# A change to a kernel

A Trainium2 kernel in raw Bass. Each change is traced through the code before it is run; then its result is given, and at the end why.

## The inputs

From the reference program:

~~~python
D_MODEL = 1024
BATCH = 1
SEQ = 512
DEPTH = 2
DEC_BATCH = 8
DEC_SEQ = 1
PAST_LEN = 2048
PAGE_SIZE = 128
N_MIXERS = 2
N_MLA_LAYERS = (DEPTH + 1) // 2
N_POOL_LAYERS = DEPTH // 2
EPS = 1e-6
N_HEADS = 8
QK_NOPE_DIM = 128
QK_ROPE_DIM = 64
V_HEAD_DIM = 128
Q_LORA_RANK = 384
KV_LORA_RANK = 256
CACHE_ROW = KV_LORA_RANK + QK_ROPE_DIM
ROPE_THETA = 10000.0
ATTN_SCALE = (QK_NOPE_DIM + QK_ROPE_DIM) ** -0.5
Q_BLOCK = 128
POOL_WINDOWS = (2, 4, 8, 16)
POOL_GROUPS = len(POOL_WINDOWS)
POOL_GROUP_DIM = D_MODEL // POOL_GROUPS
POOL_STATE_LEN = max(POOL_WINDOWS) - 1
PEER_HEADS = 8
PEER_N_KEYS = 128
PEER_N_EXPERTS = PEER_N_KEYS * PEER_N_KEYS
PEER_TOPK = 16
PEER_QUERY_DIM = 256
PEER_HALF = PEER_QUERY_DIM // 2
PEER_BLOCK = 128
PAGE_POOL_NUM = 5
PAGE_POOL_DEN = 4
kernel_name = 'hybrid_mla_pool_peer_adaln_step'
~~~

The reference program's inputs, by name, type and shape:

~~~text
x_prompt: float32 [1, 512, 1024]
x_sample: float32 [8, 1, 1024]
c_prompt: float32 [1, 1024]
c_sample: float32 [8, 1024]
cache_mla: float32 [1, 160, 128, 320]
state_pool: float32 [1, 8, 15, 1024]
page_table: int32 [8, 16]
norm_mix: float32 [2, 1024]
norm_ffn: float32 [2, 1024]
w_ada: float32 [2, 1024, 6144]
b_ada: float32 [2, 6144]
w_mla_in: float32 [1, 1024, 704]
g_q_lat: float32 [1, 384]
g_kv_lat: float32 [1, 256]
w_uq: float32 [1, 384, 1536]
w_uk: float32 [1, 256, 8, 128]
w_uv: float32 [1, 256, 8, 128]
g_qn_nope: float32 [1, 128]
g_qn_rope: float32 [1, 64]
g_kn_nope: float32 [1, 128]
g_kn_rope: float32 [1, 64]
w_mla_out: float32 [1, 1024, 1024]
w_pool: float32 [1, 4, 256, 256]
pool_scale: float32 [1, 1024]
w_peer_q: float32 [2, 1024, 2048]
peer_subkeys: float32 [2, 8, 2, 128, 128]
peer_u: float32 [2, 16384, 1024]
peer_v: float32 [2, 16384, 1024]
~~~

## The kernel

This version passes the check below. Parts that the changes do not touch are left out, as marked.

~~~python
from contextlib import ExitStack
import numpy as np
import concourse.bass as bass
from concourse import mybir
F32 = mybir.dt.float32
U32 = mybir.dt.uint32
I32 = mybir.dt.int32
ALU = mybir.AluOpType
ACT = mybir.ActivationFunctionType
AX_X = mybir.AxisListType.X
P = 128
D = 1024
DC = D // P
SEQ = 512
NT = SEQ // P
NS = 8
NC = NS + 1
PAST = 2048
PAGE = 128
NPG = PAST // PAGE
DEPTH = 2
EPS = 1e-6
NH = 8
NOPE, ROPE, VD = 128, 64, 128
QH = NOPE + ROPE
QL, KL = 384, 256
QLC, KLC = QL // P, KL // P
ROW = KL + ROPE
# ... lines 29 to 31 left out
GD = D // 4
STATE = 15
PH = 8
NK = 128
TOPK = 16
PEER_HALF = 128
NQ = PH * 2
KK = PH * TOPK
# ... lines 40 to 42 left out
ADA = 6 * D
def shape_constants():
    inv = (10000.0 ** (-np.arange(0, ROPE, 2) / ROPE)).astype(np.float32)
    pos = np.concatenate([np.arange(SEQ), np.full(NS, PAST)]).astype(np.float32)
# ... lines 47 to 59 left out
    band = np.zeros((P, 4, 4, P), np.float32)
# ... lines 61 to 69 left out
def decoder_step(nc, T, O):
    ctx = ExitStack()
    with ctx:
# ... lines 73 to 75 left out
        def sem(name):
            if name not in sems:
                sems[name] = ctx.enter_context(nc.semaphore(name))
            return sems[name]
        ada_rows = nc.dram_tensor("ada_rows", (DEPTH, NC, ADA), F32, kind="Internal").ap()
        W = 11904
        x_tok = sb("x_tok", [P, NT + 1, D])
        big = sb("big", [P, 16384])
        ring = sb("ring", [P, 8, D])
        mod_mix = sb("mod_mix", [P, 3, D])
        mod_smp = sb("mod_smp", [P, 3, D])
        hT = sb("hT", [P, DC * P])
        hbuf = sb("hbuf", [P, 3, D])
        work = sb("work", [P, W])
        small = sb("small", [P, 3 * P + NS + 2 * TOPK])
        tiny = sb("tiny", [P, 64])
        newton = sb("newton", [P, 48])
        ones = sb("ones", [P, P])
        ident = small[:, 0:P]
# ... lines 95 to 99 left out
        pos = [0]
        def region(base, size, total):
            o = pos[0]
            pos[0] += size
            assert pos[0] <= total, (pos[0], total)
# ... lines 105 to 112 stand in the diff
        w_out = ring[:, :, :]
        pos[0] = 0
        knT = region(work, NH * SEQ, W).rearrange("p (h n) -> p h n", h=NH)
        krT = region(work, SEQ, W)
        rows = region(work, (NT + 1) * ROW, W).rearrange("p (t n) -> p t n", t=NT + 1)
        latT = region(work, KLC * P, W).rearrange("p (c n) -> p c n", c=KLC)
# ... lines 119 to 124 left out
        ctxT = region(work, KLC * P, W)
        rot = sb("rot", [P, 2, ROPE])
        spare = mod_smp[:, :, :].rearrange("p m n -> p (m n)")
        gain_all = spare[:, 0:ZW + QH + NOPE]
        sq = spare[:, ZW + QH + NOPE:ZW + QH + NOPE + NH * QH]
        ks = hbuf[:, 1, :]
# ... lines 131 to 146 stand in the diff
        cact = hbuf[:, 2, 0:DC * NC].rearrange("p (c n) -> p c n", c=DC)
        def ada_bias(l):
            return work[0:NC, 0:ADA] if l == 0 else ring[0:NC, 0:6, :].rearrange("p a n -> p (a n)")
        q_abs = keep[:, 0:128].rearrange("p (c m) -> p c m", c=KLC)
        q_rot = keep[0:ROPE, 128:192]
        s_own = keep[0:1, 192:256]
        pages = sb("pages", [1, NS * NPG], mybir.dt.int32)
        pos[0] = 0
        mod_ffn = region(work, 3 * D, W).rearrange("p (m n) -> p m n", m=3)
        keysT = region(work, NQ * NK, W)
        shared = region(work, 5 * 2 * NK + 2 * D, W)
        q_tok, qT, sco, cand, hits = (shared[:, i * 2 * NK:(i + 1) * 2 * NK] for i in range(5))
        gain, mixed = shared[:, 10 * NK:10 * NK + D], shared[:, 10 * NK + D:10 * NK + 2 * D]
# ... lines 160 to 168 left out
        expert = [region(work, KK, W) for _ in range(2)]
        gate = [region(work, KK, W) for _ in range(2)]
        turn = region(work, 2 * GRP, W).bitcast(U32).rearrange("p (b j) -> p b j", b=2)
        dots = region(work, GRP, W)
        acts = region(work, GRP, W)
        wts = region(work, GRP, W)
        diag = region(work, GRP * P, W).rearrange("p (j n) -> p j n", j=GRP)
# ... lines 176 to 186 stand in the diff
        STEPS = KK // GRP
        SSTEPS = PH // GRP
        before = [0]
        for _, t in units:
            before.append(before[-1] + (STEPS if t < NT else SSTEPS))
        FREE = 2 * GRP
        ybank = lambda u: pb[4 + u % 2 * 2:6 + u % 2 * 2]
# ... lines 194 to 196 left out
        class Turns:
            def __init__(self, eng, own):
                self.eng, self.own, self.n, self.given = eng, own, {}, {}
            def next(self, name, unit=1, times=1):
                self.n[name] = self.n.get(name, 0) + unit * times
                self.eng.wait_ge(sem(name), self.n[name])
            def done(self, ins, name=None):
                name = name or self.own
                self.given[name] = self.given.get(name, 0) + 1
                ins.then_inc(sem(name), 1)
# ... lines 207 to 213 stand in the diff
        def _(sp):
            w = Turns(sp, "sp")
            def ld(dst, src, name):
                sp.dma_start(dst, src).then_inc(sem(name), 16)
            ld(small[:, :], T["small"], "consts_in")
            ld(hbuf[:, 0, 0:DC * NC].rearrange("p (c n) -> p c n", c=DC), T["cT"].rearrange("(c p) n -> p c n", p=P), "c_in")
            ld(pages[:, :], T["page_table"].rearrange("(a s) g -> a (s g)", a=1), "table_in")
# ... lines 221 to 226 left out
            for l in range(DEPTH):
                for j in range(ADA // 512):
                    i = l * (ADA // 512) + j
                    if i >= 4:
                        sp.wait_ge(sem("ada_ps"), i - 3)
# ... lines 232 to 237 left out
                    if i >= 2:
                        sp.wait_ge(sem("ada_row"), i - 1)
                        store_ada(i - 2)
            for i in (2 * ADA // 512 - 2, 2 * ADA // 512 - 1):
                sp.wait_ge(sem("ada_row"), i + 1)
                store_ada(i)
            for j in range(2):
                sp.wait_ge(sem(f"ada_out{j}"), 16 * (ADA // 512))
            def mods(dst, l, first, who, n, norm, gain_=hT):
                for m, k in ((0, 1), (1, 0), (2, 2)):
                    cols = slice((first + k) * D, (first + k + 1) * D)
                    src = ada_rows[l, NC - 1, cols].partition_broadcast(n) if who == "prompt" else ada_rows[l, 0:NS, cols]
                    ld(dst[0:n, m, :], src, "mods_in")
                ld(gain_[0:n, :], norm.partition_broadcast(n), "mods_in")
            sp.wait_ge(sem("ada_ps"), 2 * ADA // 512)
# ... lines 253 to 259 left out
            sp.wait_ge(sem("ada_row"), 2 * ADA // 512)
# ... lines 261 to 266 left out
            for n_, t in enumerate(mla_order):
# ... lines 268 to 274 left out
                else:
                    ld(O["rows_s"].rearrange("l b s n -> (l b s) n"), rows[0:NS, NT, :], "rows_out")
                    w.next("own_ready")
                    ld(own_dram, tiny[0:NS, 40:48], "own_out")
            w.next("qk_norm")
            for t in range(NT):
                w.next("x_mixed")
            sp.wait_ge(sem("rows_out"), 16 * (NT + 1))
            sp.wait_ge(sem("own_out"), 16)
            ld(s_own, own_dram.rearrange("(a s) h -> a (s h)", a=1), "own_in")
# ... lines 285 to 324 stand in the diff
                        ld(O["y_p"][0, (t - 1) * P:t * P, :], x_tok[:, t - 1, :], "y_out")
            w.next("x_routed")
            ld(O["y_s"].rearrange("b s d -> (b s) d"), x_tok[0:NS, NT, :], "y_out")
            sp.wait_ge(sem("y_out"), 16 * (NT + 1))
        @block.tensor
        def _(pe):
            w = Turns(pe, "pe")
            mm = pe.matmul
# ... lines 333 to 349 left out
            for i, t in enumerate(mla_order):
# ... lines 351 to 378 left out
                if t < NT:
# ... lines 380 to 416 left out
                    last.then_inc(sem("mix_ps"), 1)
                else:
                    for h in range(NH):
                        pe.transpose(pb[6][:, h * NS:(h + 1) * NS], q3[:, h, 0:NOPE], ident[0:n, 0:n])
                        last = pe.transpose(pb[7][0:ROPE, h * NS:(h + 1) * NS], q3[:, h, NOPE:QH], ident[0:n, 0:n])
                    last.then_inc(sem("qkT_ps"), 1)
                    w.next("qkT_ready")
                    for c in range(KLC):
                        for h in range(NH):
                            last = mm(pb[2][:, (c * NH + h) * NS:(c * NH + h + 1) * NS], w_ukT[:, h, c * P:(c + 1) * P],
                                      qnT[:, h * NS:(h + 1) * NS], start=True, stop=True)
# ... lines 428 to 472 stand in the diff
                              start=(c == 0), stop=(c == KLC - 1))
            last.then_inc(sem("o_ps"), 1)
            w.next("o_ready")
            for b in range(2):
                for h in range(NH):
                    last = mm(pb[6 + b][0:NS, :], oT_s[:, h * NS:(h + 1) * NS], w_out[:, h, b * 512:(b + 1) * 512],
                              start=(h == 0), stop=(h == NH - 1))
            last.then_inc(sem("mix_ps"), 1)
            def pool(t):
# ... lines 482 to 508 stand in the diff
                t = units[v][1]
                n = tokens(t)
                w.next("h_ready")
                for c in range(DC):
                    k = c if n == NS else c % 4
                    last = pe.transpose(pb[3 if c // 4 or n == NS else 0][:, k * n:k * n + n], hbuf[0:n, v % 3, c * P:(c + 1) * P],
                                        ident[0:n, 0:n])
                last.then_inc(sem("peer_hT_ps"), 1)
            def queries(v, h, first=False):
                n = tokens(units[v][1])
# ... lines 519 to 525 stand in the diff
                              start=(c == 0), stop=(c == DC - 1))
                last.then_inc(sem("q_ps"), 1)
            def queries_T(v, h):
                n = tokens(units[v][1])
                pe.wait_ge(sem("q_ready"), first_head(v, h) + 1)
                if n == NS:
                    pe.sem_inc(sem("wait_done"), 1)
# ... lines 533 to 542 left out
            def expert_turn(u, k):
                n = tokens(units[u][1])
                for j in range(GRP):
                    pe.wait_ge(sem("diag_set"), k * GRP + (before[u] * GRP + GRP + j + 1))
                    pe.wait_ge(sem(f"v_in{j}"), k * 16 + (before[u] + 1) * 16)
                    for half in range(2):
                        last = mm(ybank(u)[half][0:n, :], diag[:, j, 0:n], ring[:, GRP + j, half * 512:(half + 1) * 512],
                                  start=False, stop=False, skip_group_check=True)
                    last.then_inc(sem("v_used"), 1)
            def open_y(u):
                n = tokens(units[u][1])
# ... lines 554 to 564 stand in the diff
                    for k in range(4):
                        if u is not None:
                            expert_turn(u, h * 4 + k)
                        if not last:
                            (lambda: queries(v, h + 1), lambda: queries_T(v, h + 1), lambda: key_scores(v, h + 1), lambda: None)[k]()
                        elif nxt is not None:
# ... lines 571 to 575 left out
                head(PH - 1, True)
                if u is not None:
                    close_y(u)
                if nxt is not None:
                    key_scores(nxt, 0)
            pe.sem_inc(sem("v_used"), FREE)
# ... lines 582 to 589 stand in the diff
                    key_scores(u, 0)
                    route(u, None, u + 1)
                if t < NT:
                    route(u + 1, u, u + 2 if t + 2 <= NT else None)
                else:
                    w.next("route_done")
                    for half in range(2):
# ... lines 597 to 605 left out
        def _(act):
            w = Turns(act, "act_step")
            def copy(out, in_, name=None):
                w.done(act.activation(out, in_, ACT.Copy), name)
# ... lines 610 to 618 left out
            for t in mla_order:
# ... lines 620 to 654 left out
                for h in range(NH):
# ... lines 656 to 658 left out
                    copy(pT[:, 0:keys], pb[2][:, 0:keys], "pT_ready")
                    w.next("cT_ps")
                    copy(ctxT[:, :], pb[3][:, 0:256], "cT_ready")
                w.next("o_ps")
# ... lines 663 to 685 stand in the diff
                n = tokens(units[v][1])
                w.next("peer_hT_ps")
                if n == P:
                    copy(hT[:, 0:512], pb[0][:, :])
                    copy(hT[:, 512:1024], pb[3][:, :], "peer_hT_ready")
                else:
                    copy(hT[:, 0:DC * NS], pb[3][:, 0:DC * NS], "peer_hT_ready")
            def copy_queries(v, h):
                n = tokens(units[v][1])
                act.wait_ge(sem("q_ps"), first_head(v, h) + 1)
                act.activation(q_tok[0:n, :], pb[0][0:n, 0:2 * NK], ACT.Copy).then_inc(sem("q_ready"), 1)
# ... lines 697 to 700 left out
            def copy_scores(v, h):
# ... lines 702 to 704 left out
                act.activation(sco[0:n, :], pb[2][0:n, 0:2 * NK], ACT.Copy).then_inc(sem("sco_ready"), 1)
# ... lines 706 to 719 left out
            def route(v, u, nxt):
# ... lines 721 to 730 left out
                with act.Fori(0, PH - 1) as h:
                    head(h, False)
                head(PH - 1, True)
                if nxt is not None:
                    copy_scores(nxt, 0)
            for u, (l, t) in enumerate(units):
                if t == 0:
# ... lines 738 to 748 stand in the diff
                    copy_scores(u, 0)
                    route(u, None, u + 1)
                if t < NT:
                    route(u + 1, u, u + 2 if t + 2 <= NT else None)
                else:
                    w.next("lane_ps")
                    for half in range(2):
# ... lines 756 to 759 left out
        def _(pool):
            nc.gpsimd.memset(ones[:, :], 1.0).then_inc(sem("ones_set"), 1)
            for u, (l, t) in enumerate(units):
                pool.wait_ge(sem("expert_set"), u + 1)
                if u == 0:
                    pool.wait_ge(sem("mix_ps"), NT + 1)
                with pool.Fori(0, (before[u + 1] - before[u]) // 2) as r:
                    for half in range(2):
                        base = before[u] + half
                        pool.wait_ge(sem("u_used"), r * 2 * GRP + (base * GRP + GRP))
                        pool.sem_inc(sem("slot_turn"), 1)
                        pool.wait_ge(sem("v_used"), r * 2 * GRP + (base * GRP + GRP))
                        pool.sem_inc(sem("slot_turn"), 1)
                        src = expert[u % 2].bitcast(U32) if t < NT else e_lane
                        pool.tensor_copy(turn[:, half, :], src[:, bass.ds(r * 2 * GRP + half * GRP, GRP)]).then_inc(sem("turn_set"), 1)
                        pool.wait_ge(sem("turn_set"), r * 2 + (base + 1))
                        pool.sem_inc(sem("slot_turn"), 1)
                        for kind, table, used in (("u", T["peer_u"].rearrange("l e d -> (l e) d"), "u_used"),
                                                  ("v", T["peer_v"].rearrange("l e d -> (l e) d"), "v_used")):
                            for j in range(GRP):
                                pool.wait_ge(sem(used), r * 2 * GRP + (base * GRP + GRP + j + 1))
                                pool.sem_inc(sem("slot_turn"), 1)
# ... lines 782 to 785 left out
        def _(dve):
            w = Turns(dve, "dve_step")
            d = w.done
            tt, ts, stt = dve.tensor_tensor, dve.tensor_scalar, dve.scalar_tensor_tensor
# ... lines 790 to 794 left out
            for i in range(2 * ADA // 512):
# ... lines 796 to 800 left out
                d(tt(mod_mix[0:NC, 0, i % 2 * 512:(i % 2 + 1) * 512], pb[i % 2][0:NC, :], bias[:, j * 512:(j + 1) * 512], ALU.add), "ada_row")
            def inverse_root(y, v, t, link):
                link(ts(y.bitcast(I32), v.bitcast(I32), -0.5, float(0x5F3759DF), ALU.mult, ALU.add))
                for _ in range(3):
                    link(tt(t, y, y, ALU.mult))
                    link(stt(t, t, -0.5, v, ALU.mult, ALU.mult))
# ... lines 807 to 813 stand in the diff
                inverse_root(tiny[0:n, 2:3], tiny[0:n, 1:2], newton[0:n, 0:1], d)
                d(stt(hb[0:n, :], xt[0:n, :], tiny[0:n, 2:3], m[0:n, 0, :], ALU.mult, ALU.mult))
                d(tt(hb[0:n, :], hb[0:n, :], m[0:n, 1, :], ALU.add), "h_ready")
            def add_mixed(t, gate_, name="x_mixed", banks=None, tmp=hT):
                n = tokens(t)
                for b, bank in enumerate(banks or pb[6:8]):
                    part = slice(b * 512, (b + 1) * 512)
                    d(tt(tmp[0:n, part], bank[0:n, :], gate_[0:n, part], ALU.mult))
                    d(tt(x_tok[0:n, t, part], x_tok[0:n, t, part], tmp[0:n, part], ALU.add), name if b else None)
# ... lines 823 to 828 left out
            def rotate(out1, out2, m1, m2):
                half = ROPE // 2
                d(tt(out1, m1[..., 0:half], m2[..., half:ROPE], ALU.subtract))
                return tt(out2, m2[..., 0:half], m1[..., half:ROPE], ALU.add)
            for i, t in enumerate(mla_order):
# ... lines 834 to 892 left out
                for h in range(NH):
                    if h + 1 < NH:
                        row_max(h + 1)
                    w.next("p_ready")
                    d(dve.reciprocal(tiny[:, 61:62], tiny[:, 58 + h % 2:59 + h % 2]))
                    d(ts(probs[:, h % 2, 0:keys], probs[:, h % 2, 0:keys], tiny[:, 61:62], None, ALU.mult), "p_norm")
# ... lines 899 to 910 stand in the diff
                        ins.then_inc(sem("smp_step"), 1)
                        dve.wait_ge(sem("smp_step"), r * LINKS + at[0])
# ... lines 913 to 943 stand in the diff
            LINKS_HEAD = 26
            def rank(v, h, last, nxt):
                l, t = units[v]
                n = tokens(t)
                G = first_head(v, h)
                at = [0]
                def e(ins, name=None):
                    if name is None:
                        at[0] += 1
                        ins.then_inc(sem("head_step"), 1)
                        dve.wait_ge(sem("head_step"), G * LINKS_HEAD + at[0])
                    else:
                        ins.then_inc(sem(name), 1)
                        dve.wait_ge(sem(name), G + (2 if name == "sides_done" else 1))
                def link(ins):
                    e(ins)
                    dve.sem_inc(sem("link_done"), 1)
                def topk(src, rest, v8, i8):
                    dve.sem_inc(sem("link_done"), 1)
# ... lines 963 to 1000 left out
            def expert_turn(u, k):
                t = units[u][1]
                hb = hbuf[:, u % 3, :] if t < NT else hbuf[:, (u + 1) % 3, :]
# ... lines 1004 to 1011 left out
                dve.sem_inc(sem("dots_set"), 1)
                dve.wait_ge(sem("acts_set"), k + (before[u] + 2))
                dve.wait_ge(sem("diag_set"), k * GRP + (before[u] * GRP + GRP))
                tt(wts[:, :], acts[:, :], g_all[:, bass.ds(k * GRP, GRP)], ALU.mult).then_inc(sem("wts_set"), 1)
            def route(v, u, nxt):
# ... lines 1017 to 1024 left out
                if units[v][1] < NT:
                    dve.sem_inc(sem("expert_set"), 1)
                else:
                    dve.sem_inc(sem("route_done"), 1)
            dve.sem_inc(sem("u_used"), FREE)
            dve.sem_inc(sem("acts_set"), 1)
            dve.sem_inc(sem("diag_set"), GRP)
            dve.sem_inc(sem("sides_done"), 1)
# ... lines 1033 to 1055 stand in the diff
                else:
                    w.next("lane_ps")
                    pick = lane_pick[:, :].rearrange("p (a h k) -> p a h k", a=2, h=PH)
                    d(tt(pick, pb[2][:, 0:2 * KK].rearrange("p (a h k) -> p a h k", a=2, h=PH), lane.unsqueeze(1).unsqueeze(1).to_broadcast([P, 2, PH, TOPK]), ALU.mult))
                    d(dve.tensor_reduce(g_lane[:, :], pick[:, 1], AX_X, ALU.add))
                    d(dve.tensor_reduce(e_pick[:, :], pick[:, 0], AX_X, ALU.add))
                    d(ts(e_lane[:, :], e_pick[:, :], 1.0, None, ALU.mult), "expert_set")
# ... lines 1063 to 1072 left out
def kernel(**inputs):
# ... lines 1074 to 1082 left out
    arrays, T, O = {}, {}, {}
    for name, a in host.items():
        arrays["in_" + name] = a
        T[name] = nc.dram_tensor("in_" + name, a.shape, mybir.dt.from_np(a.dtype), kind="ExternalInput").ap()
    for name, shape in _OUTS:
        O[name] = nc.dram_tensor("out_" + name, shape, F32, kind="ExternalOutput").ap()
# ... lines 1089 to 1091 left out
~~~

## The check

Each version is built for the chip and then run in the instruction-level simulator with its race detector on. The run must end, and the outputs must be finite and agree with the reference within bounds. A version can fail by a data race, a semaphore race, a deadlock, NaN or inf, wrong values, a read of memory that it has not written, or a refusal by the build. The simulator fills memory that was never written with NaN and refuses most reads of bytes that still belong to an earlier tile.

## Change 1, to the kernel above

~~~diff
--- before.py
+++ after.py
@@ -105,8 +105,10 @@
             return base[:, o:o + size]
         w_in = region(big, DC * ZW, 16384).rearrange("p (c n) -> p c n", c=DC)
         w_uq = region(big, QLC * NH * QH, 16384).rearrange("p (c n) -> p c n", c=QLC)
+        w_uk_at = pos[0]
         w_uk = region(big, KLC * NH * NOPE, 16384).rearrange("p (c n) -> p c n", c=KLC)
         w_uv = region(big, KLC * NH * VD, 16384).rearrange("p (c n) -> p c n", c=KLC)
+        w_ukT_at = pos[0]
         w_ukT = region(big, NH * KL, 16384).rearrange("p (h n) -> p h n", h=NH)
         w_q = big[:, :].rearrange("p (c n) -> p c n", c=DC)
         w_ada = big[:, :].rearrange("p (s c n) -> p s c n", s=4, c=DC)
@@ -131,16 +133,19 @@
         oT = hbuf[:, 2, :]
         probs = hT[:, :].rearrange("p (b n) -> p b n", b=2)
         pos[0] = 0
-        cached = region(work, (NPG + 1) * ROW, W).rearrange("p (g n) -> p g n", g=NPG + 1)
-        cachedT = region(work, 2 * 3 * P, W).rearrange("p (b n) -> p b n", b=2)
-        ksq = region(work, 2 * D, W).rearrange("p (b n) -> p b n", b=2)
-        kss = region(work, NPG * NH, W)
-        krn = region(work, NPG * NH, W)
-        krt = region(work, NPG * NH, W)
-        sc_s = region(work, (NPG + 1) * NH, W).rearrange("p (g h) -> p g h", g=NPG + 1)
-        ps_s = region(work, (NPG + 1) * NH, W).rearrange("p (g h) -> p g h", g=NPG + 1)
-        ctx_s = region(work, KLC * NH * NS, W).rearrange("p (c h s) -> p c h s", c=KLC, h=NH)
-        oT_s = region(work, NH * NS, W)
+        cached = region(work, 2 * (NPG + 1) * ROW, W).rearrange("p (b g n) -> p b g n", b=2, g=NPG + 1)
+        after_mix = mod_mix[:, :, :].rearrange("p m n -> p (m n)")
+        pos[0] = 0
+        cachedT = region(after_mix, 2 * 3 * P, 3 * D).rearrange("p (b n) -> p b n", b=2)
+        kss = region(after_mix, NPG * NH, 3 * D)
+        krn = region(after_mix, NPG * NH, 3 * D)
+        krt = region(after_mix, NPG * NH, 3 * D)
+        sc_s = region(after_mix, (NPG + 1) * NH, 3 * D).rearrange("p (g h) -> p g h", g=NPG + 1)
+        ps_s = region(after_mix, (NPG + 1) * NH, 3 * D).rearrange("p (g h) -> p g h", g=NPG + 1)
+        ctx_s = region(after_mix, KLC * NH * NS, 3 * D).rearrange("p (c h s) -> p c h s", c=KLC, h=NH)
+        oT_s = region(after_mix, NH * NS, 3 * D)
+        ksq = hbuf[:, 0:2, :]
+        PGRP = 4
         keep = sb("keep", [P, 256])
         own_dram = nc.dram_tensor("own_scores", (NS, NH), F32, kind="Internal").ap()
         zero = causal
@@ -176,11 +181,11 @@
         e_lane = region(work, PH, W).bitcast(U32)
         g_lane = region(work, PH, W)
         e_pick = region(work, PH, W)
-        lane_pick = region(work, 2 * KK, W)
-        band, dT = shared[:, 0:16 * P], shared[:, 16 * P:16 * P + D]
-        state = mod_smp[:, 0, :]
-        pool_gain = mod_smp[:, 1, :]
-        w_pool = big[:, 0:DC * GD].rearrange("p (c n) -> p c n", c=DC)
+        lane_pick = cand
+        w_pool = region(work, DC * GD, W).rearrange("p (c n) -> p c n", c=DC)
+        dT = [shared[:, 0:D], mixed]
+        band = ring[:, 0:2, :].rearrange("p a n -> p (a n)")
+        pool_gain, state = ring[:, 2, :], ring[:, 3, :]
         pb = [ctx.enter_context(nc.psum_tensor(f"bank{i}", [P, 512], F32)) for i in range(8)]
         units = [(l, t) for l in range(DEPTH) for t in range(NT + 1)]
         tokens = lambda t: P if t < NT else NS
@@ -207,7 +212,7 @@
                 self.eng.wait_ge(sem(name), self.given[name])
         for name in ("x_in", "consts_in", "c_in", "b_in", "table_in", "mix_w_in", "out_w_in", "gains_in", "rot_in",
                      "mods_in", "keys_in", "query_w_in", "pool_in", "state_in", "rows_out", "own_out", "own_in",
-                     "y_out", "state_out", "dve_step", "act_step", "idx_read", "slot_turn"):
+                     "y_out", "state_out", "dve_step", "act_step", "idx_read", "slot_turn", "pool_w_in", "smp_mods_in", "link_done", "wait_done", "head_step", "smp_step"):
             sem(name)
         block = ctx.enter_context(nc.Block())
         @block.sync
@@ -285,40 +290,57 @@
             w.next("smp_clear")
             ld(mod_smp[0:NS, 2, :], ada_rows[0, 0:NS, 2 * D:3 * D], "mods_in")
             w.next("table_in", 16)
-            sp.sem_inc(sem("cached_free"), 1)
-            with sp.Fori(0, NS) as r:
-                sp.wait_ge(sem("cached_free"), r + 1)
+            def load_pages(r, b):
                 for g in range(NPG):
                     page = sp.value_load(pages[0:1, bass.ds(r * NPG + g, 1)], min_val=0, max_val=T["cache_mla"].shape[1] - 1)
-                    ld(cached[:, g, :], T["cache_mla"][0, bass.ds(page, 1)].rearrange("a p n -> (a p) n"), f"page_in{g}")
-                ld(cached[0:1, NPG, 0:KL], O["rows_s"][0, bass.ds(r, 1), 0, 0:KL], f"page_in{NPG}")
+                    ld(cached[:, b, g, :], T["cache_mla"][0, bass.ds(page, 1)].rearrange("a p n -> (a p) n"), f"page_in{g // PGRP}_{b}")
+                ld(cached[0:1, b, NPG, 0:KL], O["rows_s"][0, bass.ds(r, 1), 0, 0:KL], f"page_in{NPG // PGRP}_{b}")
+            def query_weights(l, chunks):
+                for c in chunks:
+                    ld(w_q[:, c, :], T["w_peer_q"][l, c * P:(c + 1) * P, :], "query_w_in")
+            load_pages(0, 0)
+            load_pages(1, 1)
+            free_chunks = [c for c in range(DC) if (c + 1) * PH * 2 * NK <= w_uk_at or c * PH * 2 * NK >= w_ukT_at]
+            query_weights(0, free_chunks)
+            with sp.Fori(0, NS // 2 - 1) as r:
+                for b in range(2):
+                    sp.wait_ge(sem("ctx_ps"), r * 2 + (b + 1))
+                    load_pages(r * 2 + (2 + b), b)
             w.next("x_mixed")
             for l in range(DEPTH):
                 if l:
+                    w.next("mods_set")
+                    w.next("route_done")
+                    ld(keysT, T["subkeysT"][l], "keys_in")
+                    query_weights(l, range(DC))
                     w.next("x_routed")
-                    ld(w_pool, T["w_pool"][0].rearrange("g (a p) n -> p (g a) n", p=P), "pool_in")
+                    ld(pool_gain, T["pool_scale"][0].partition_broadcast(P), "pool_in")
                     ld(band.rearrange("p (k n) -> p k n", k=16), T["band"].rearrange("p (k n) -> p k n", k=16), "pool_in")
-                    mods(mod_mix, 1, 0, "prompt", P, T["norm_mix"][1])
-                    ld(pool_gain, T["pool_scale"][0].partition_broadcast(P), "pool_in")
-                    w.next("mods_set")
+                    for m, k in ((0, 1), (1, 0), (2, 2)):
+                        ld(mod_smp[0:NS, m, :], ada_rows[l, 0:NS, k * D:(k + 1) * D], "smp_mods_in")
+                    ld(state[0:NS * STATE], T["state_pool"].rearrange("l b r d -> (l b r) d"), "state_in")
+                    ld(O["pst_s"][0, :, 0:STATE - 1, :], T["state_pool"][0, :, 1:STATE, :], "state_out")
+                    w.next("smp_mods_set")
+                    mods(mod_ffn, l, 3, "prompt", P, T["norm_ffn"][l], gain)
                     for t in range(NT):
                         w.next("x_mixed")
-                    ld(O["pst_p"][0, 0], hbuf[P - STATE:P, (NT - 1) % 2, :], "state_out")
-                    mods(mod_mix, 1, 0, "sample", NS, T["norm_mix"][1])
-                    w.next("mods_set")
-                    ld(state[0:NS * STATE], T["state_pool"].rearrange("l b r d -> (l b r) d"), "state_in")
-                    ld(O["pst_s"][0, :, 0:STATE - 1, :], T["state_pool"][0, :, 1:STATE, :], "state_out")
+                    ld(O["pst_p"][0, 0], hbuf[P - STATE:P, (NT - 1) % 3, :], "state_out")
                     w.next("x_mixed")
-                    ld(O["pst_s"][0, :, STATE - 1, :], hbuf[0:NS, NT % 2, :], "state_out")
-                ld(w_q, T["w_peer_q"][l].rearrange("(c p) n -> p c n", p=P), "query_w_in")
-                ld(keysT, T["subkeysT"][l], "keys_in")
-                mods(mod_ffn, l, 3, "prompt", P, T["norm_ffn"][l], gain)
+                    ld(O["pst_s"][0, :, STATE - 1, :], hbuf[0:NS, NT % 3, :], "state_out")
+                else:
+                    mods(mod_ffn, l, 3, "prompt", P, T["norm_ffn"][l], gain)
+                    ld(keysT, T["subkeysT"][l], "keys_in")
+                    query_weights(l, [c for c in range(DC) if c not in free_chunks])
                 for m, k in ((0, 1), (1, 0), (2, 2)):
                     ld(mod_smp[0:NS, m, :], ada_rows[l, 0:NS, (3 + k) * D:(4 + k) * D], "smp_mods_in")
                 w.next("mods_set")
                 if l:
                     sp.wait_ge(sem("state_out"), 48)
                     sp.sem_inc(sem("hbuf_free"), 1)
+                else:
+                    w.next("smp_mods_set")
+                    ld(w_pool, T["w_pool"][0].rearrange("g (a p) n -> p (g a) n", p=P), "pool_w_in")
+                    mods(mod_mix, 1, 0, "prompt", P, T["norm_mix"][1], gain)
                 for t in range(1, NT + 1):
                     w.next("x_routed")
                     if l:
@@ -428,45 +450,62 @@
                     last.then_inc(sem("qa_ps"), 1)
             w.next("smp_clear")
             w.next("ones_set")
-            with pe.Fori(0, NS) as r:
-                def turn_page(g):
-                    pe.wait_ge(sem(f"page_in{g}"), r * 16 + 16)
-                    for c in range(KLC):
-                        pe.transpose(pb[6 + g % 2][:, c * P:(c + 1) * P], cached[:, g, c * P:(c + 1) * P], ident)
-                    pe.transpose(pb[6 + g % 2][0:ROPE, 2 * P:3 * P], cached[:, g, KL:ROW], ident).then_inc(sem("page_ps"), 1)
-                turn_page(0)
+            def turn_page(r, b, g):
+                if g % PGRP == 0:
+                    pe.wait_ge(sem(f"page_in{g // PGRP}_{b}"), (r - b) * (16 * PGRP // 2) + 16 * PGRP)
+                for c in range(KLC):
+                    pe.transpose(pb[6 + g % 2][:, c * P:(c + 1) * P], cached[:, b, g, c * P:(c + 1) * P], ident)
+                pe.transpose(pb[6 + g % 2][0:ROPE, 2 * P:3 * P], cached[:, b, g, KL:ROW], ident).then_inc(sem("page_ps"), 1)
+            def spread_max(r, b):
+                pe.wait_ge(sem("s_max"), r + 1)
+                pe.transpose(pb[4 + b][0:NH, 0:P], tiny[:, 0:NH], ident).then_inc(sem("max_ps"), 1)
+            def spread_max2(r, b):
+                pe.wait_ge(sem("max_diag"), r + 1)
+                mm(pb[4 + b][:, P:P + NH], ones[0:NH, :], tiny[0:NH, 16:16 + NH], start=True, stop=True).then_inc(sem("maxb_ps"), 1)
+            def context(r, b):
+                pe.wait_ge(sem("p_sum"), r + 1)
+                mm(pb[4 + b][:, 144:144 + NH], ones[:, :], tiny[:, 24:24 + NH], start=True, stop=True)
+                pe.wait_ge(sem(f"page_in{NPG // PGRP}_{b}"), (r - b) * 8 + 16)
+                for c in range(KLC):
+                    for g in range(NPG + 1):
+                        last = mm(pb[4 + b][:, 160 + c * NH:160 + (c + 1) * NH], cached[:, b, g, c * P:(c + 1) * P], ps_s[:, g, :],
+                                  start=(g == 0), stop=(g == NPG))
+                last.then_inc(sem("ctx_ps"), 1)
+            def sequence(r, b, last_one):
                 for g in range(NPG):
                     if g + 1 < NPG:
-                        turn_page(g + 1)
-                    pe.wait_ge(sem("pageT"), r * NPG + g + 1)
-                    b = g % 2
+                        turn_page(r, b, g + 1)
+                    elif not last_one:
+                        turn_page(r + 1, 1 - b, 0)
+                    pe.wait_ge(sem("pageT"), r * NPG + (g + 1))
+                    if g == 0 and not (isinstance(r, int) and r == 0):
+                        pe.wait_ge(sem("ctx_ready"), r)
+                    h = g % 2
+                    at = g * 16
                     for c in range(KLC):
-                        mm(pb[4][:, g * 16:g * 16 + 8], cachedT[:, b, c * P:(c + 1) * P], q_abs[:, c, bass.ds(r * NH, NH)],
+                        mm(pb[4 + b][:, at:at + 8], cachedT[:, h, c * P:(c + 1) * P], q_abs[:, c, bass.ds(r * NH, NH)],
                            start=(c == 0), stop=(c == KLC - 1), skip_group_check=True)
-                    mm(pb[4][:, g * 16 + 8:g * 16 + 16], cachedT[0:ROPE, b, 2 * P:3 * P], q_rot[:, bass.ds(r * NH, NH)],
+                    mm(pb[4 + b][:, at + 8:at + 16], cachedT[0:ROPE, h, 2 * P:3 * P], q_rot[:, bass.ds(r * NH, NH)],
                        start=True, stop=True, skip_group_check=True)
-                    if g >= 2:
-                        pe.wait_ge(sem("k_squares"), r * NPG + g - 1)
+                    if not (isinstance(r, int) and r == 0 and g < 2):
+                        pe.wait_ge(sem("k_squares"), r * NPG + (g - 1))
                     for half in range(2):
                         for c in range(KLC):
-                            last = mm(pb[2 * b + half][:, :], cachedT[:, b, c * P:(c + 1) * P], w_uk[:, c, half * 512:(half + 1) * 512],
+                            last = mm(pb[2 * h + half][:, :], cachedT[:, h, c * P:(c + 1) * P], w_uk[:, c, half * 512:(half + 1) * 512],
                                       start=(c == 0), stop=(c == KLC - 1))
                     last.then_inc(sem("kk_ps"), 1)
-                pe.wait_ge(sem("s_max"), r + 1)
-                pe.transpose(pb[5][0:NH, 0:P], tiny[:, 0:NH], ident).then_inc(sem("max_ps"), 1)
-                pe.wait_ge(sem("max_diag"), r + 1)
-                mm(pb[5][:, P:P + NH], ones[0:NH, :], tiny[0:NH, 16:16 + NH], start=True, stop=True).then_inc(sem("maxb_ps"), 1)
-                pe.wait_ge(sem("p_sum"), r + 1)
-                mm(pb[5][:, 144:144 + NH], ones[:, :], tiny[:, 24:24 + NH], start=True, stop=True)
-                pe.wait_ge(sem(f"page_in{NPG}"), r * 16 + 16)
-                for c in range(KLC):
-                    for g in range(NPG + 1):
-                        last = mm(pb[5][:, 160 + c * NH:160 + (c + 1) * NH], cached[:, g, c * P:(c + 1) * P], ps_s[:, g, :],
-                                  start=(g == 0), stop=(g == NPG))
-                last.then_inc(sem("ctx_ps"), 1)
-                pe.wait_ge(sem("ctx_ps"), r + 1)
-                pe.sem_inc(sem("cached_free"), 1)
-            pe.wait_ge(sem("ctx_ready"), NS)
+                    if g in tail_steps and not (isinstance(r, int) and r == 0):
+                        tail_steps[g](r - 1, 1 - b)
+            tail_steps = {3: spread_max, 5: spread_max2, 9: context}
+            turn_page(0, 0, 0)
+            sequence(0, 0, False)
+            with pe.Fori(0, NS // 2 - 1) as i:
+                sequence(i * 2 + 1, 1, False)
+                sequence(i * 2 + 2, 0, False)
+            sequence(NS - 1, 1, True)
+            for step in tail_steps.values():
+                step(NS - 1, 1)
+            pe.wait_ge(sem("ctx_ready"), NS + 1)
             for h in range(NH):
                 for c in range(KLC):
                     last = mm(pb[0][:, h * NS:(h + 1) * NS], w_uv[:, c, h * VD:(h + 1) * VD], ctx_s[:, c, h, :],
@@ -482,27 +521,30 @@
                 n = tokens(t)
                 w.next("h_ready")
                 if t == 0:
-                    w.next("pool_in", 16, 3)
+                    w.next("pool_w_in", 16)
+                    w.next("pool_in", 16, 2)
                 if t == NT:
                     w.next("state_in", 16)
-                hb = hbuf[:, t % 2, :]
+                hb = hbuf[:, t % 3, :]
                 bd = band.rearrange("p (k g n) -> p k g n", k=4, g=4)
                 for c in range(DC):
-                    out = pb[c // 4 if n == P else 0][:, (c % 4 if n == P else c) * n:(c % 4 if n == P else c) * n + n]
+                    out = pb[t % 2 * 2 + (c // 4 if n == P else 0)][:, (c % 4 if n == P else c) * n:(c % 4 if n == P else c) * n + n]
                     ch = slice(c * P, (c + 1) * P)
                     if t == NT:
                         mm(out, state[0:NS * STATE, ch], bd[0:NS * STATE, 3, c // 2, 0:NS], start=True, stop=False)
                         last = mm(out, hb[0:NS, ch], bd[0:NS, 3, c // 2, NS:2 * NS], start=False, stop=True)
                     else:
                         if t:
-                            mm(out, hbuf[:, (t - 1) % 2, ch], bd[:, 2, c // 2, :], start=True, stop=False)
+                            mm(out, hbuf[:, (t - 1) % 3, ch], bd[:, 2, c // 2, :], start=True, stop=False)
                         last = mm(out, hb[:, ch], bd[:, min(t, 1), c // 2, :], start=(t == 0), stop=True)
                 last.then_inc(sem("dT_ps"), 1)
+            def pool_map(t):
+                n = tokens(t)
                 w.next("dT_ready")
                 for g in range(4):
                     for a in range(2):
                         c = 2 * g + a
-                        last = mm(pb[6 + g // 2][0:n, g % 2 * GD:(g % 2 + 1) * GD], dT[:, c * n:(c + 1) * n], w_pool[:, c, :],
+                        last = mm(pb[4 + t % 2 * 2 + g // 2][0:n, g % 2 * GD:(g % 2 + 1) * GD], dT[t % 2][:, c * n:(c + 1) * n], w_pool[:, c, :],
                                   start=(a == 0), stop=(a == 1))
                 last.then_inc(sem("mix_ps"), 1)
             def hidden_T(v):
@@ -519,7 +561,7 @@
                 if first:
                     w.next("peer_hT_ready")
                     if units[v][1] == 0:
-                        w.next("query_w_in", 16)
+                        w.next("query_w_in", 16, DC)
                         w.next("keys_in", 16)
                 for c in range(DC):
                     last = mm(pb[0][0:n, 0:2 * NK], hT[:, c * n:(c + 1) * n], w_q[:, c, bass.ds(h * 2 * NK, 2 * NK)],
@@ -554,11 +596,11 @@
                 if u >= 2:
                     pe.wait_ge(sem("x_routed"), u - 1)
                 for half in range(2):
-                    mm(ybank(u)[half][0:n, :], zero[:, 0:n], w_q[:, 0, half * 512:(half + 1) * 512],
-                       start=True, stop=False, skip_group_check=True)
+                    for k in range(4):
+                        mm(ybank(u)[half][0:n, k * P:(k + 1) * P], zero[:, 0:n], ident, start=True, stop=False, skip_group_check=True)
             def close_y(u):
                 n = tokens(units[u][1])
-                mm(ybank(u)[1][0:n, 0:64], zero[:, 0:n], w_q[:, 0, 0:64], start=False, stop=True, skip_group_check=True)\
+                mm(ybank(u)[1][0:n, 0:64], zero[:, 0:n], ident[:, 0:64], start=False, stop=True, skip_group_check=True)\
                     .then_inc(sem("y_ps"), 1)
             def route(v, u, nxt):
                 def head(h, last):
@@ -582,8 +624,11 @@
             for u, (l, t) in enumerate(units):
                 if t == 0:
                     if l:
+                        pool(0)
                         for k in range(NT + 1):
-                            pool(k)
+                            if k < NT:
+                                pool(k + 1)
+                            pool_map(k)
                     hidden_T(u)
                     queries(u, 0, True)
                     queries_T(u, 0)
@@ -663,23 +708,30 @@
                 copy(oT[:, 0:512], pb[4][:, :])
                 copy(oT[:, 512:1024], pb[5][:, :], "o_ready")
             w.next("smp_clear")
-            with act.Fori(0, NS) as r:
+            def square(r, k):
+                act.wait_ge(sem("kk_ps"), r * NPG + (k + 1))
+                if not (isinstance(r, int) and r == 0 and k < 2):
+                    act.wait_ge(sem("k_sums"), r * NPG + (k - 1))
+                for half in range(2):
+                    last = act.activation(ksq[:, k % 2, half * 512:(half + 1) * 512], pb[2 * (k % 2) + half][:, :], ACT.Square)
+                last.then_inc(sem("k_squares"), 1)
+            def exp_scores(r):
+                act.wait_ge(sem("s_shift"), r + 1)
+                act.activation(ps_s[:, :, :], sc_s[:, :, :], ACT.Exp).then_inc(sem("ps_ready"), 1)
+            def sequence(r):
                 for g in range(NPG):
-                    def square(k):
-                        act.wait_ge(sem("kk_ps"), r * NPG + k + 1)
-                        if k >= 2:
-                            act.wait_ge(sem("k_sums"), r * NPG + k - 1)
-                        for half in range(2):
-                            last = act.activation(ksq[:, k % 2, half * 512:(half + 1) * 512], pb[2 * (k % 2) + half][:, :], ACT.Square)
-                        last.then_inc(sem("k_squares"), 1)
-                    act.wait_ge(sem("page_ps"), r * NPG + g + 1)
+                    act.wait_ge(sem("page_ps"), r * NPG + (g + 1))
                     act.activation(cachedT[:, g % 2, 0:256], pb[6 + g % 2][:, 0:256], ACT.Copy)
                     act.activation(cachedT[0:ROPE, g % 2, 256:384], pb[6 + g % 2][0:ROPE, 256:384], ACT.Copy).then_inc(sem("pageT"), 1)
                     if g:
-                        square(g - 1)
-                square(NPG - 1)
-                act.wait_ge(sem("s_shift"), r + 1)
-                act.activation(ps_s[:, :, :], sc_s[:, :, :], ACT.Exp).then_inc(sem("ps_ready"), 1)
+                        square(r, g - 1)
+                    if g == 7 and not (isinstance(r, int) and r == 0):
+                        exp_scores(r - 1)
+                square(r, NPG - 1)
+            sequence(0)
+            with act.Fori(1, NS) as r:
+                sequence(r)
+            exp_scores(NS - 1)
             w.next("o_ps")
             copy(oT_s[:, :], pb[0][:, 0:64], "o_ready")
             def copy_hidden_T(v):
@@ -738,11 +790,13 @@
                     if l:
                         for k in range(NT + 1):
                             w.next("dT_ps")
+                            if k >= 2:
+                                act.wait_ge(sem("mix_ps"), NT + k)
                             if k < NT:
-                                copy(dT[:, 0:512], pb[0][:, :])
-                                copy(dT[:, 512:1024], pb[1][:, :], "dT_ready")
+                                copy(dT[k % 2][:, 0:512], pb[k % 2 * 2][:, :])
+                                copy(dT[k % 2][:, 512:1024], pb[k % 2 * 2 + 1][:, :], "dT_ready")
                             else:
-                                copy(dT[:, 0:DC * NS], pb[0][:, 0:DC * NS], "dT_ready")
+                                copy(dT[k % 2][:, 0:DC * NS], pb[k % 2 * 2][:, 0:DC * NS], "dT_ready")
                     copy_hidden_T(u)
                     copy_queries(u, 0)
                     copy_queries_T(u, 0)
@@ -807,7 +861,7 @@
                     link(stt(y, t, 1.5, y, ALU.add, ALU.mult))
             def set_mods(m, n, gain_=hT, loads=("mods_in", 16, 4)):
                 w.next(*loads)
-                d(stt(m[0:n, 0, :], m[0:n, 0, :], 1.0, gain_[0:n, :], ALU.add, ALU.mult), "mods_set" if loads[0] == "mods_in" else None)
+                d(stt(m[0:n, 0, :], m[0:n, 0, :], 1.0, gain_[0:n, :], ALU.add, ALU.mult), "mods_set" if loads[0] == "mods_in" else "smp_mods_set")
             def norm(xt, hb, m, n):
                 d(stt(hb[0:n, :], xt[0:n, :], 1.0, xt[0:n, :], ALU.mult, ALU.mult, accum_out=tiny[0:n, 0:1]))
                 d(ts(tiny[0:n, 1:2], tiny[0:n, 0:1], 1.0 / D, EPS, ALU.mult, ALU.add))
@@ -899,12 +953,13 @@
                 w.next("mix_ps")
                 add_mixed(t, mod_mix[:, 2, :])
             d(dve.memset(sc_s[:, :, :], LOWEST))
-            d(dve.memset(cached[:, NPG, :], 0.0), "smp_clear")
+            for b in range(2):
+                d(dve.memset(cached[:, b, NPG, :], 0.0), "smp_clear" if b else None)
             w.next("own_in", 16)
             d(dve.memset(zero, 0.0), "zero_set")
-            LINKS = 16
-            with dve.Fori(0, NS) as r:
-                at = [0]
+            LINKS = 14
+            def chain(r, start):
+                at = [start]
                 def e(ins, name=None):
                     if name is None:
                         at[0] += 1
@@ -913,31 +968,55 @@
                     else:
                         ins.then_inc(sem(name), 1)
                         dve.wait_ge(sem(name), r + 1)
-                for g in range(NPG):
-                    dve.wait_ge(sem("k_squares"), r * NPG + g + 1)
-                    dve.tensor_reduce(kss[:, g * NH:(g + 1) * NH], ksq[:, g % 2, :].rearrange("p (h d) -> p h d", h=NH), AX_X, ALU.add)\
-                        .then_inc(sem("k_sums"), 1)
+                return e, at
+            def final_scores(r, b):
                 dve.wait_ge(sem("k_sums"), r * NPG + NPG)
+                e, at = chain(r, 0)
                 e(ts(kss[:, :], kss[:, :], 1.0 / NOPE, EPS, ALU.mult, ALU.add))
                 inverse_root(krn[:, :], kss[:, :], krt[:, :], e)
                 dve.wait_ge(sem("kk_ps"), r * NPG + NPG)
-                both = pb[4][:, 0:256].rearrange("p (g a h) -> p g a h", g=NPG, a=2)
+                both = pb[4 + b][:, 0:256].rearrange("p (g a h) -> p g a h", g=NPG, a=2)
                 e(tt(sc_s[:, 0:NPG, :], both[:, :, 0, :], krn[:, :].rearrange("p (g h) -> p g h", g=NPG), ALU.mult))
                 e(tt(sc_s[:, 0:NPG, :], sc_s[:, 0:NPG, :], both[:, :, 1, :], ALU.add))
                 e(ts(sc_s[0:1, NPG, :], s_own[:, bass.ds(r * NH, NH)], 1.0, None, ALU.mult))
                 e(dve.tensor_reduce(tiny[:, 0:NH], sc_s[:, :, :].rearrange("p g h -> p h g"), AX_X, ALU.max), "s_max")
+                assert at[0] == LINKS
+            def top(r, b):
                 dve.wait_ge(sem("max_ps"), r + 1)
-                e(dve.tensor_reduce(tiny[0:NH, 8:9], pb[5][0:NH, 0:P], AX_X, ALU.max))
-                e(ts(tiny[0:NH, 16:24], ident[0:NH, 0:NH], tiny[0:NH, 8:9], None, ALU.mult), "max_diag")
+                dve.tensor_reduce(tiny[0:NH, 8:9], pb[4 + b][0:NH, 0:P], AX_X, ALU.max).then_inc(sem("smp_tail"), 1)
+                dve.wait_ge(sem("smp_tail"), r * 2 + 1)
+                ts(tiny[0:NH, 16:24], ident[0:NH, 0:NH], tiny[0:NH, 8:9], None, ALU.mult).then_inc(sem("max_diag"), 1)
+            def shift(r, b):
                 dve.wait_ge(sem("maxb_ps"), r + 1)
-                e(tt(sc_s[:, :, :], sc_s[:, :, :], pb[5][:, P:P + NH].unsqueeze(1).to_broadcast([P, NPG + 1, NH]), ALU.subtract), "s_shift")
+                tt(sc_s[:, :, :], sc_s[:, :, :], pb[4 + b][:, P:P + NH].unsqueeze(1).to_broadcast([P, NPG + 1, NH]), ALU.subtract)\
+                    .then_inc(sem("s_shift"), 1)
+            def sums(r, b):
                 dve.wait_ge(sem("ps_ready"), r + 1)
-                e(dve.tensor_reduce(tiny[:, 24:24 + NH], ps_s[:, :, :].rearrange("p g h -> p h g"), AX_X, ALU.add), "p_sum")
+                dve.tensor_reduce(tiny[:, 24:24 + NH], ps_s[:, :, :].rearrange("p g h -> p h g"), AX_X, ALU.add).then_inc(sem("p_sum"), 1)
+            def contexts(r, b):
                 dve.wait_ge(sem("ctx_ps"), r + 1)
-                e(dve.reciprocal(tiny[:, 32:40], pb[5][:, 144:144 + NH]))
-                e(tt(ctx_s[:, :, :, bass.ds(r, 1)].rearrange("p c h s -> p c (h s)"), pb[5][:, 160:160 + 2 * NH].rearrange("p (c h) -> p c h", c=KLC),
-                     tiny[:, 32:40].unsqueeze(1).to_broadcast([P, KLC, NH]), ALU.mult), "ctx_ready")
-                assert at[0] == LINKS
+                dve.reciprocal(tiny[:, 32:40], pb[4 + b][:, 144:144 + NH]).then_inc(sem("smp_tail"), 1)
+                dve.wait_ge(sem("smp_tail"), r * 2 + 2)
+                tt(ctx_s[:, :, :, bass.ds(r, 1)].rearrange("p c h s -> p c (h s)"), pb[4 + b][:, 160:160 + 2 * NH].rearrange("p (c h) -> p c h", c=KLC),
+                   tiny[:, 32:40].unsqueeze(1).to_broadcast([P, KLC, NH]), ALU.mult).then_inc(sem("ctx_ready"), 1)
+            tail_steps = {4: top, 6: shift, 8: sums, 14: contexts}
+            def sequence(r, b):
+                for g in range(NPG):
+                    dve.wait_ge(sem("k_squares"), r * NPG + (g + 1))
+                    dve.tensor_reduce(kss[:, g * NH:(g + 1) * NH], ksq[:, g % 2, :].rearrange("p (h d) -> p h d", h=NH), AX_X, ALU.add)\
+                        .then_inc(sem("k_sums"), 1)
+                    if g in tail_steps and not (isinstance(r, int) and r == 0):
+                        tail_steps[g](r - 1, 1 - b)
+                final_scores(r, b)
+            dve.sem_inc(sem("ctx_ready"), 1)
+            sequence(0, 0)
+            with dve.Fori(0, NS // 2 - 1) as i:
+                sequence(i * 2 + 1, 1)
+                sequence(i * 2 + 2, 0)
+            sequence(NS - 1, 1)
+            for step in tail_steps.values():
+                step(NS - 1, 1)
+            dve.wait_ge(sem("ctx_ready"), NS + 1)
             w.next("mods_in", 16)
             w.next("mix_ps")
             add_mixed(NT, mod_smp[:, 2, :])
@@ -1033,23 +1112,23 @@
             for u, (l, t) in enumerate(units):
                 if t == 0:
                     if l:
-                        w.next("pool_in", 16, 3)
-                        set_mods(mod_mix, P)
+                        w.next("pool_in", 16, 2)
                         d(tt(mod_mix[:, 2, :], mod_mix[:, 2, :], pool_gain, ALU.mult))
-                        for k in range(NT):
-                            norm(x_tok[:, k, :], hbuf[:, k % 2, :], mod_mix, P)
+                        norm(x_tok[:, 0, :], hbuf[:, 0, :], mod_mix, P)
+                        set_mods(mod_smp, NS, gain, ("smp_mods_in", 16, 3))
+                        d(tt(mod_smp[0:NS, 2, :], mod_smp[0:NS, 2, :], pool_gain[0:NS], ALU.mult))
+                        for k in range(NT + 1):
+                            if k < NT:
+                                norm(x_tok[:, k + 1, :], hbuf[:, (k + 1) % 3, :], mod_mix if k + 1 < NT else mod_smp, tokens(k + 1))
                             w.next("mix_ps")
-                            add_mixed(k, mod_mix[:, 2, :])
-                        set_mods(mod_mix, NS)
-                        d(tt(mod_mix[0:NS, 2, :], mod_mix[0:NS, 2, :], pool_gain[0:NS], ALU.mult))
-                        norm(x_tok[:, NT, :], hbuf[:, NT % 2, :], mod_mix, NS)
-                        w.next("mix_ps")
-                        add_mixed(NT, mod_mix[:, 2, :])
+                            add_mixed(k, (mod_mix if k < NT else mod_smp)[:, 2, :], "x_mixed", pb[4 + k % 2 * 2:6 + k % 2 * 2])
                     set_mods(mod_ffn, P, gain)
                     if l:
                         w.next("hbuf_free")
                     norm(x_tok[:, t, :], hbuf[:, u % 3, :], mod_ffn, P)
                     set_mods(mod_smp, NS, gain, ("smp_mods_in", 16, 3))
+                    if not l:
+                        set_mods(mod_mix, P, gain)
                     route(u, None, u + 1)
                 if t < NT:
                     route(u + 1, u, u + 2 if t + 2 <= NT else None)
~~~

### Trace

1. Hunks in order.
- Layout: `cached` doubles in `work`. `cachedT`, `kss`, `sc_s`, `ps_s`, `ctx_s`, `oT_s` move to `mod_mix`, and `ksq` to `hbuf[:, 0:2]`. `lane_pick` becomes `cand`, `w_pool` moves into `work`, `dT` gets two buffers, and `band`, `pool_gain`, `state` move to `ring`.
- SP: pages are prefetched on grouped semaphores, `w_q` is loaded in chunks, and the pool, modulation and key loads come earlier.
- PE, ACT, DVE samples: the tail of sequence r-1 runs inside sequence r, in banks 4 and 5 by parity.
- Pool layer: one unit ahead, `hbuf` modulo 3, banks 0-3 and 4-7.
- `open_y`/`close_y` take `ident`; `smp_mods_set` is new.

2. Space. `cached` is 2*17*320 = 10880 of 11904. `after_mix` adds 768+384+272+128+64 = 1616 of 3072. In the FFN layout 3072+2048+3328 = 8448; the printed later regions (GRP 4) give 9516, and `w_pool` 2048 gives 11564. Lines 160 to 168 are left out, so the total cannot be formed; 340 columns remain, and `lane_pick` gave up 256.

3. Early `w_q`. `w_in` takes 8*704 = 5632 and `w_uq` 4608, so `w_uk_at` = 10240 and `w_ukT_at` = 14336. Chunks of 2048 give free chunks 0-4 and 7. Do `w_uk` and `w_uv` survive? They lie in 10240:14336, chunks 5 and 6, which load after `w.next("x_mixed")`. The free chunks follow `smp_clear`, which DVE gives after the prompt `mix_ps`. Eight loads meet `query_w_in, 16, DC`.

4. Page counts. A group of four gives 64. `(r - b) * 32 + 64` is 64 for r=0,1, 128 for r=2,3, and 256 for r=6,7. The own row gives 16, 32, up to 64. Each wait is for the full total, and the next load on that semaphore follows `ctx_ps` at r*2+b+1, after `context` of the buffer's last user. SP's loop has three trips, loading sequences 2 to 7. Both NPG rows are cleared, and `smp_clear` sits on the second memset, whose predecessor was waited for.

5. Can the interleaving lock? In sequence 1, PE g=3 waits `s_max` >= 1, from `final_scores(0)`. DVE g=4 needs `k_squares` 21; ACT makes it at g=5 from pages and kk that PE issued at g=4. PE g=5 waits `max_diag`, then free. DVE g=6 needs square(6), which ACT issues at g=7 before `exp_scores(0)`, so `s_shift` can arrive. PE g=9 waits `p_sum`; DVE g=8 needs square(8), done by ACT at g=9 after `page_ps` 26 and `kk_ps` 25, both issued. Page 0 of sequence 2, at PE g=15, needs the reload, whose `ctx_ps` 1 came at g=9. No cycle; after sequence 7 the four steps run in the same order.

6. Banks 4 and 5. Sequence r writes scores in 4+b while the tail of r-1 uses 4+(1-b). Does sequence 2 overwrite bank 4 before `contexts(0)` reads it? PE waits `ctx_ready` >= 2 at g=0; DVE gives one at the start and one per `contexts`, so 2 means contexts(0) is done. Sequence 7 waits 7, contexts(5). The last wait is NS + 1 = 9. `spread_max` overwrites scores only after `s_max`, so after DVE's reads. Context accumulation opens one group at a time, so a start cannot clear the written-bits of another open group.

7. Shared buffers. `cachedT` of page g is written after `page_ps`, whose transpose follows the matmuls of g-2; the Trainium skill's tensor engine page states that matmuls complete in program order. Banks 6/7 are guarded by `pageT`, banks 0-3 by `k_squares` at r*16+g-1, `ksq` by `k_sums` at r*16+k-1. `ps_s` is rewritten only after `s_shift`, which needs a PE tail behind the previous context. `sc_s` is rewritten after `ps_ready`.

8. DVE chain. Links in `final_scores`: 1 + 10 + 3 = 14, equal to `LINKS`. `smp_tail` gives r*2+1 from `top` and r*2+2 from `contexts`; the reads of `tiny[8:9]` and `tiny[32:40]` follow those waits; the skill's VectorE page measured stale reads of such a dependent operand with no semaphore between two consecutive DVE ops. All earlier `tiny` readers answer through PE semaphores; the last pair, contexts(6) and contexts(7), has waited DVE links between.

9. `open_y`. Four starts in one bank: the PSUM page says each clears the bank's bits on the quadrants it writes, but not its data. Columns 0:384 hold zero with clear bits, and 384:512 zero with set bits. The first expert matmul overwrites or adds to zero, which agree.

10. Modulations. DVE `mods_set` order after the samples is ffn 0, mix 1, ffn 1. `gain` is replaced by norm_mix[1] only after `smp_mods_set` 1, and by norm_ffn[1] after 2. `dT` covers `shared` 0:1024 and 2304:3328, so `gain` at 1280:2304 is untouched by it. Could the FFN scratch hit `gain` meanwhile? Lines 1004 to 1011 are left out; the printed names do not use it. `mod_mix` is reloaded after the sample `x_mixed`, when `oT_s` and `ctx_s` are dead.

11. Layer 1 loads. `keysT` and `w_q` follow `route_done`, after the last ranking, hence after every query and score matmul; later expert turns no longer read `w_q`. Ring loads follow the last `x_routed`, and layer 1 gathers wait for `expert_set`.

12. Pool pipeline. norm(k+1) writes `hbuf[(k+1)%3]`, last read by pool(k-1); DVE has waited for mix_ps(k-1), issued after pool(k). pool_map(k) reuses the bank of k-2: for k<4, pool(k+1) waited `h_ready` after add_mixed(k-1); for k=4, pool(4)'s `h_ready` follows add_mixed(2). ACT's wait NT+k is 6 at k=2, exactly pool_map(0) after five earlier ones. pool(k+1) reuses banks read by dT copy k-1, already confirmed by `dT_ready`. State copies read `hbuf[0]` and `hbuf[1]`; DVE's next norm goes to hbuf[2] and waits `hbuf_free` after `state_out` 48 = three transfers. `lane_pick` on `cand` is written after ranking ends.

13. Weighing. No printed line gives a fault. The riskiest new access is the score write to bank 4+b beside the delayed tail, closed by `pe.wait_ge(sem("ctx_ready"), r)`. Remaining doubts are the space in lines 160 to 168 and hidden users of `gain`. The forecast is a pass.

Verdict before the run: it passes the check (chance of passing: 80 in 100).

### Result

The version passed the check.

## Why change 1 passed

A near version failed with a data race:

~~~text
PsumBankConflict: PSUM bank conflict (core 0): DVE READ(bank4) and the earlier PE WRITE(bank4) both use PSUM bank 4, partitions 0-31, and nothing orders them: the earlier instruction is PE instruction #1145 and engine DVE is only synchronized with PE instructions through #1130.
Prior Instruction I-2806 :  PE Matmult out=[dt.float32@bank4_set+272:[[512, 128], [1, 8]]] in=[dt.float32@keep_set:R[PE_tmp_2782][[256, 128], [1, 8]], dt.float32@mod_mix_set+512:[[3072, 128], [1, 128]]] start_tensor_calc=False stop_tensor_calc=True tile_size=(128, 128) tile_position=(0, 0) 
[cut]
~~~

From that version to this one (the hunks that bear on the fault; 2 others are left out):

~~~diff
--- before.py
+++ after.py
@@ -459,15 +459,15 @@
             def spread_max(r, b):
                 pe.wait_ge(sem("s_max"), r + 1)
-                pe.transpose(pb[5][0:NH, 0:P], tiny[:, 0:NH], ident).then_inc(sem("max_ps"), 1)
+                pe.transpose(pb[4 + b][0:NH, 0:P], tiny[:, 0:NH], ident).then_inc(sem("max_ps"), 1)
             def spread_max2(r, b):
                 pe.wait_ge(sem("max_diag"), r + 1)
-                mm(pb[5][:, P:P + NH], ones[0:NH, :], tiny[0:NH, 16:16 + NH], start=True, stop=True).then_inc(sem("maxb_ps"), 1)
+                mm(pb[4 + b][:, P:P + NH], ones[0:NH, :], tiny[0:NH, 16:16 + NH], start=True, stop=True).then_inc(sem("maxb_ps"), 1)
             def context(r, b):
                 pe.wait_ge(sem("p_sum"), r + 1)
-                mm(pb[5][:, 144:144 + NH], ones[:, :], tiny[:, 24:24 + NH], start=True, stop=True)
+                mm(pb[4 + b][:, 144:144 + NH], ones[:, :], tiny[:, 24:24 + NH], start=True, stop=True)
                 pe.wait_ge(sem(f"page_in{NPG // PGRP}_{b}"), (r - b) * 8 + 16)
                 for c in range(KLC):
                     for g in range(NPG + 1):
-                        last = mm(pb[5][:, 160 + c * NH:160 + (c + 1) * NH], cached[:, b, g, c * P:(c + 1) * P], ps_s[:, g, :],
+                        last = mm(pb[4 + b][:, 160 + c * NH:160 + (c + 1) * NH], cached[:, b, g, c * P:(c + 1) * P], ps_s[:, g, :],
                                   start=(g == 0), stop=(g == NPG))
                 last.then_inc(sem("ctx_ps"), 1)
@@ -479,10 +479,12 @@
                         turn_page(r + 1, 1 - b, 0)
                     pe.wait_ge(sem("pageT"), r * NPG + (g + 1))
+                    if g == 0 and not (isinstance(r, int) and r == 0):
+                        pe.wait_ge(sem("ctx_ready"), r)
                     h = g % 2
-                    at = b * 256 + g * 16
+                    at = g * 16
                     for c in range(KLC):
-                        mm(pb[4][:, at:at + 8], cachedT[:, h, c * P:(c + 1) * P], q_abs[:, c, bass.ds(r * NH, NH)],
+                        mm(pb[4 + b][:, at:at + 8], cachedT[:, h, c * P:(c + 1) * P], q_abs[:, c, bass.ds(r * NH, NH)],
                            start=(c == 0), stop=(c == KLC - 1), skip_group_check=True)
-                    mm(pb[4][:, at + 8:at + 16], cachedT[0:ROPE, h, 2 * P:3 * P], q_rot[:, bass.ds(r * NH, NH)],
+                    mm(pb[4 + b][:, at + 8:at + 16], cachedT[0:ROPE, h, 2 * P:3 * P], q_rot[:, bass.ds(r * NH, NH)],
                        start=True, stop=True, skip_group_check=True)
                     if not (isinstance(r, int) and r == 0 and g < 2):
@@ -974,5 +976,5 @@
                 inverse_root(krn[:, :], kss[:, :], krt[:, :], e)
                 dve.wait_ge(sem("kk_ps"), r * NPG + NPG)
-                both = pb[4][:, b * 256:(b + 1) * 256].rearrange("p (g a h) -> p g a h", g=NPG, a=2)
+                both = pb[4 + b][:, 0:256].rearrange("p (g a h) -> p g a h", g=NPG, a=2)
                 e(tt(sc_s[:, 0:NPG, :], both[:, :, 0, :], krn[:, :].rearrange("p (g h) -> p g h", g=NPG), ALU.mult))
                 e(tt(sc_s[:, 0:NPG, :], sc_s[:, 0:NPG, :], both[:, :, 1, :], ALU.add))
@@ -980,21 +982,21 @@
                 e(dve.tensor_reduce(tiny[:, 0:NH], sc_s[:, :, :].rearrange("p g h -> p h g"), AX_X, ALU.max), "s_max")
                 assert at[0] == LINKS
-            def top(r):
+            def top(r, b):
                 dve.wait_ge(sem("max_ps"), r + 1)
-                dve.tensor_reduce(tiny[0:NH, 8:9], pb[5][0:NH, 0:P], AX_X, ALU.max).then_inc(sem("smp_tail"), 1)
+                dve.tensor_reduce(tiny[0:NH, 8:9], pb[4 + b][0:NH, 0:P], AX_X, ALU.max).then_inc(sem("smp_tail"), 1)
                 dve.wait_ge(sem("smp_tail"), r * 2 + 1)
                 ts(tiny[0:NH, 16:24], ident[0:NH, 0:NH], tiny[0:NH, 8:9], None, ALU.mult).then_inc(sem("max_diag"), 1)
-            def shift(r):
+            def shift(r, b):
                 dve.wait_ge(sem("maxb_ps"), r + 1)
-                tt(sc_s[:, :, :], sc_s[:, :, :], pb[5][:, P:P + NH].unsqueeze(1).to_broadcast([P, NPG + 1, NH]), ALU.subtract)\
+                tt(sc_s[:, :, :], sc_s[:, :, :], pb[4 + b][:, P:P + NH].unsqueeze(1).to_broadcast([P, NPG + 1, NH]), ALU.subtract)\
                     .then_inc(sem("s_shift"), 1)
-            def sums(r):
+            def sums(r, b):
                 dve.wait_ge(sem("ps_ready"), r + 1)
                 dve.tensor_reduce(tiny[:, 24:24 + NH], ps_s[:, :, :].rearrange("p g h -> p h g"), AX_X, ALU.add).then_inc(sem("p_sum"), 1)
-            def contexts(r):
+            def contexts(r, b):
                 dve.wait_ge(sem("ctx_ps"), r + 1)
-                dve.reciprocal(tiny[:, 32:40], pb[5][:, 144:144 + NH]).then_inc(sem("smp_tail"), 1)
+                dve.reciprocal(tiny[:, 32:40], pb[4 + b][:, 144:144 + NH]).then_inc(sem("smp_tail"), 1)
                 dve.wait_ge(sem("smp_tail"), r * 2 + 2)
-                tt(ctx_s[:, :, :, bass.ds(r, 1)].rearrange("p c h s -> p c (h s)"), pb[5][:, 160:160 + 2 * NH].rearrange("p (c h) -> p c h", c=KLC),
+                tt(ctx_s[:, :, :, bass.ds(r, 1)].rearrange("p c h s -> p c (h s)"), pb[4 + b][:, 160:160 + 2 * NH].rearrange("p (c h) -> p c h", c=KLC),
                    tiny[:, 32:40].unsqueeze(1).to_broadcast([P, KLC, NH]), ALU.mult).then_inc(sem("ctx_ready"), 1)
             tail_steps = {4: top, 6: shift, 8: sums, 14: contexts}
@@ -1005,6 +1007,7 @@
                         .then_inc(sem("k_sums"), 1)
                     if g in tail_steps and not (isinstance(r, int) and r == 0):
-                        tail_steps[g](r - 1)
+                        tail_steps[g](r - 1, 1 - b)
                 final_scores(r, b)
+            dve.sem_inc(sem("ctx_ready"), 1)
             sequence(0, 0)
             with dve.Fori(0, NS // 2 - 1) as i:
~~~

The easiest place to break is the new overlap. PE writes the scores of sequence r while DVE still reads those of r-1 in `final_scores`, whose `kk_ps` wait covers only r-1.

In the near version both sets sat in `pb[4]`, parted only by `at = b * 256 + g * 16`. The message's PE write at `bank4+272` fits b=1, g=1, with c=1 of `cachedT` (`mod_mix_set+512`). DVE was synchronized with PE only through #1130, and the write is #1145. The DVE read's operands are cut off. It is likely the `both` read of the previous sequence at columns 0:256. The columns are disjoint but the bank is the same. The message and the Trainium skill's PSUM page give the deciding rule: two engines must be ordered per bank and quadrant, not per address.

Here `pb[4 + b]` puts the next sequence's scores in the other bank, and the tail steps follow the same parity. Bank 4+b returns two sequences later. There `pe.wait_ge(sem("ctx_ready"), r)`, with DVE's one initial increment, requires `contexts(r - 2)` to be complete: 2 for r=2, 7 for r=7. Inside one sequence, `s_max`, `max_diag` and `p_sum` order PE's tail writes after DVE's earlier reads of the bank.

The trace in hindsight. The forecast was right. Step 6 decided it: scores and the earlier tail use opposite banks, and `ctx_ready` guards the reuse. It did not name the read that likely collided in the near version, `final_scores(r-1)` beside the first pages of sequence r; its parity argument covers that read.

Step 5 did not trace the new `ctx_ready` wait for a cycle. There is none: `contexts(r - 1)` at DVE g=14 needs `square(r, 14)`, fed by pages and products that PE has issued by g=14 of sequence r.

The space total in step 2 and the hidden users of `gain` in step 10 rested on left-out lines; the pass settles both for the build and the simulator. A chip run: not run.

To carry over. When work of one iteration is overlapped with the next, give each PSUM bank a list of PE writes and DVE reads in flight together, and count disjoint columns of one bank as a conflict; for alternating banks, check the wait that guards reuse two iterations later.
